# A change to a kernel

A Trainium2 kernel in raw Bass. Each change is traced through the code before it is run; then its result is given, and at the end why.

## The inputs

From the reference program:

~~~python
D_MODEL = 1024
BATCH = 1
SEQ = 256
DEPTH = 2
GRID_W = 64
CTX_LEN = 256
N_MIXERS = 3
N_MOD = 9
D_FF = 2816
MACARON_W = 0.5
NORM_EPS = 1e-6
NEG_INF = -1e9
DA_HEADS = 8
DA_HEAD_DIM = 64
DA_Q_BLOCK = 128
ROPE_BASE = 10000.0
ROPE_PAIRS = DA_HEAD_DIM // 4
NA_HEADS = 16
NA_HEAD_DIM = D_MODEL // NA_HEADS
NA_ROWS = 8
NA_COLS = 16
RW_HEAD = 64
RW_HEADS = D_MODEL // RW_HEAD
RW_DECAY_LORA = 64
RW_AAA_LORA = 64
RW_GATE_LORA = 160
RW_LN_EPS = 64e-5
RMS_EPS = 1e-6
Q_BLOCK = 128
MLA_HEADS = 4
MLA_NOPE = 64
MLA_ROPE = 32
MLA_V = 64
MLA_Q_LORA = 256
MLA_KV_LORA = 128
MLA_WIDTH = MLA_HEADS * MLA_V
ROPE_THETA = 10000.0
GDN_HEADS = 4
GDN_DK = 128
GDN_DV = 128
GDN_CONV = 4
GDN_CHUNK = 64
GDN_WIDTH = GDN_HEADS * GDN_DV
MOBA_HEADS = 4
MOBA_DH = 64
MOBA_BLOCK = 256
MOBA_TOPK = 3
MOBA_WIDTH = MOBA_HEADS * MOBA_DH
T5_BUCKETS = 32
T5_MAX_DIST = 2048
MIX_WIDTH = MLA_WIDTH + GDN_WIDTH + MOBA_WIDTH
IN_COLS = sum(IN_SIZES)
_drawn_inputs = setup_inputs
def setup_inputs(seed=0):
    out = dict(first_inputs(seed))
    for name, value in second_inputs(seed + 1).items():
        if name != "x":
            out[name + "_2"] = value
    return out
def setup_inputs(seed=0):
    import zlib
    import numpy as np
    out = dict(_drawn_inputs(seed))
    spreads = {}
    factors = {'da_subln_g': 3.15,
     'na_rpb': 5.884,
     'norm_w_2': 6.126,
     'mla_q_norm_2': 8.0,
     'mla_kv_norm_2': 8.0,
     'gdn_norm_w_2': 8.0,
     't5_table_2': 3.663,
     'final_norm_w_2': 2.808}
    for name, (base, spread) in spreads.items():
        noise = np.random.default_rng([zlib.crc32(name.encode()), seed]).standard_normal(out[name].shape)
        drawn = base * np.exp(spread * noise) if base else spread * noise
        out[name] = __import__('jax').numpy.asarray(drawn.astype(out[name].dtype))
    for name, factor in factors.items():
        out[name] = (out[name] * factor).astype(out[name].dtype)
    return out
~~~

## The kernel

This version passes the check below. Parts that the changes do not touch are left out, as marked.

~~~python
from contextlib import ExitStack, contextmanager
import numpy as np
import concourse.bass as bass
from concourse import mybir
F32 = mybir.dt.float32
F32R = mybir.dt.float32r
ALU = mybir.AluOpType
ACT = mybir.ActivationFunctionType
AX = mybir.AxisListType
P = 128
D = 1024
DC = D // P
CTX, SEQ = 256, 256
T = CTX + SEQ
TT = T // P
LAYERS = 2
N_MOD = 9
F = 2816
FC = F // P
F0 = 12
SLOT = DC * 256
EPS = 1e-6
ADA_N = 512
ADA_HEAD = 5
GRID_W = 64
ROWS = SEQ // GRID_W
NA_ROWS, NA_COLS = 8, 16
NA_H = 16
RPB_R, RPB_C = 2 * NA_ROWS - 1, 2 * NA_COLS - 1
SPAN = (ROWS - 1) * RPB_C + GRID_W
LAM_INIT = 0.2
NEG = -1e30
IN2 = 3752
MLA_H, NOPE, ROPE, MLA_QK = 4, 64, 32, 96
GH = 4
GN = GH * (SEQ // P)
LEVELS = 7
CONV = 4
TAB = 384
PAD = CONV - 1
CONST_COLS = {}
# ... lines 42 to 104 left out
CONSTS = _constants()
class Tally:
    def __init__(self):
        self.n, self.term = 0, None
    def up(self, k=1):
        self.n += k
        return self.now()
    def now(self):
        return self.n if self.term is None else self.term + self.n
class Banks(Tally):
    def __init__(self, first, count):
        super().__init__()
        self.first, self.count, self.turn = first, count, None
    def take(self):
        bank = self.first + self.n % self.count
        free = self.n // self.count
        if self.turn is not None:
            free = self.turn + free
        return bank, self.up(), free
# ... lines 124 to 126 left out
        before = [t.n for t, _ in tallies]
# ... lines 128 to 139 left out
def build(nc, A, out, const, tab_dram, rows_dram):
    with ExitStack() as ctx:
        def sb(name, shape):
            return ctx.enter_context(nc.sbuf_tensor(name, shape, F32))
        def sem(name):
            return ctx.enter_context(nc.semaphore(name))
        banks = ctx.enter_context(nc.psum_tensor("banks", [P, 8, 512], F32))
        psum = [banks[:, b, :] for b in range(8)]
        hT = sb("hT", [P, DC, T])
        with nc.sbuf_tensor("scratch", [P, 2 * DC * T], F32) as scratch:
            pass
        uR = ctx.enter_context(nc.sbuf_tensor("uR", [P, 2, DC, T], F32R))
        with nc.sbuf_tensor("gR", [P, 2, F0, T], F32R) as gR:
# ... lines 153 to 156 left out
        wh = ctx.enter_context(nc.sbuf_tensor("wh", [P, 2, SLOT], F32R))
        wl = ctx.enter_context(nc.sbuf_tensor("wl", [P, 2, SLOT], F32R))
# ... lines 159 to 163 left out
        lams = sb("lams", [P, 8])
        warm = sb("warm", [P, 1])
        stat = sb("stat", [P, 2, 32])
        diag = sb("diag", [P, T])
        half = sb("half", [P, 2, T])
        with nc.sbuf_tensor("ada_buf", [P, 768 + DC * ADA_N], F32) as ada_buf:
# ... lines 170 to 195 left out
        HH = NA_H // 2
# ... lines 197 to 199 left out
        def c(name):
            a, b = CONST_COLS[name]
            return cst[:, a:b]
# ... lines 203 to 211 left out
        def piece(store, n):
            at[0] += n
            return store[:, at[0] - n:at[0]]
        def three(ap, m):
            return ap.rearrange("p (m n) -> p m n", m=m)
        convin = three(piece(big, 12 * (SEQ + 4)), 12)
# ... lines 218 to 237 left out
        XT = three(piece(big, GN * P), GN)
        Ym = three(piece(big, GN * P), GN)
        LT = three(piece(big, GN * P), GN)
# ... lines 241 to 245 left out
        EG = three(piece(yflat, GH * P), GH)
# ... lines 247 to 256 left out
        def v_norm(l, g):
            return vec[:, 0, (l * 6 + g) * DC:(l * 6 + g + 1) * DC]
        V_C, V_CC, V_NW = 96, 104, 112
        V_FIN, V_SUB, V_Q, V_KV, V_GN = 72, 80, 81, 85, 87
# ... lines 261 to 296 left out
        var_ready = sem("var_ready")
        root_ready = sem("root_ready")
# ... lines 299 to 325 left out
        block = ctx.enter_context(nc.Block())
        def da_items():
            for h in range(8):
                for t in range(TT):
                    nk = CTX if t < CTX // P else T
                    yield dict(
                        q=[bigc[64 * j:64 * j + 64, h, t * P:t * P + P] for j in range(2)],
                        k=[bigc[64 * j:64 * j + 64, 8 + h, 0:nk] for j in range(2)], nk=nk, scale=0.125,
                        v=[vtok[:, kt, h * P:h * P + P] for kt in range(nk // P)], rows=(0, P), cols=t * P)
        def na_items():
            for h in range(NA_H):
                r = 64 * (h % 2)
                for t in range(SEQ // P):
                    yield dict(
                        q=[bigc[r:r + 64, h // 2, CTX + t * P:CTX + t * P + P]], k=[bigc[r:r + 64, 8 + h // 2, :]],
                        nk=T, scale=1.0, na=(h, t),
                        v=[vtok[:, kt, h * 64:h * 64 + 64] for kt in range(TT)], rows=(r, r + 64), cols=t * P)
        def mla_items():
            for h in range(MLA_H):
                r = 64 * (h % 2)
                for t in range(2):
                    nk = (t + 1) * P
                    yield dict(q=[mq[0:MLA_QK, h, t * P:t * P + P]], k=[mk[0:MLA_QK, h, 0:nk]], nk=nk, scale=1.0,
                               bias=brev[:, 4, P * (1 - t):P * (1 - t) + nk],
                               v=[mv[:, kt, h * 64:h * 64 + 64] for kt in range(t + 1)], rows=(r, r + 64), cols=t * P)
        def moba_items():
            for h in range(4):
                r = 64 * (h % 2)
                for t in range(2):
                    nk = (t + 1) * P
                    yield dict(q=[mbq[r:r + 64, h // 2, t * P:t * P + P]], k=[mbk[r:r + 64, h // 2, 0:nk]], nk=nk,
                               scale=1.0, bias=brev[:, h, P * (1 - t):P * (1 - t) + nk],
                               v=[mbv[:, kt, h * 64:h * 64 + 64] for kt in range(t + 1)], rows=(r, r + 64),
                               cols=t * P)
        def item_base(counter, n):
            counter[0] += n
            return counter[0] - n
        HY = [(0, 256), (256, 160), (416, 256)] + [(672 + 256 * b, 256) for b in range(8)] + \
             [(2720, 8), (2728, 256), (2984, 256), (3240, 256), (3496, 256)]
        STAGES = ["ada", "ffn00", "da", "ffn01", "ffn10", "na", "ffn11", "hy0", "hy1"]
        run = STAGES
        ADA_STAGES = ("ffn00", "ffn01", "ffn10")
        ADA_TAIL = [24, 27, 30, 33]
        ADA_TAIL_FIRST = 16
        DA_STEPS = range(-8, 37)
        def da_unit(n):
            g, i = divmod(n + 8, 8)
            return (g, i) if g < 4 else (4, None)
        def da_head(n, after):
            h, r = divmod(n - 3 - after, 4)
            return h if r == 0 and 0 <= h < 8 else None
        def da_products():
            plan, taken, full = {}, 0, 0
            def take(key, counted=1):
                nonlocal taken, full
                full += counted
                plan[key] = (taken % 2, taken // 2, full)
                taken += 1
# ... lines 384 to 396 left out
        GA = da_products()
        def ada_parts(st):
            return (False, True) if st == "ffn10" else (st in ADA_STAGES,) * 2
        SIZES = []
        for st in run:
# ... lines 402 to 408 left out
        U_BEFORE_NA = 5 * 2 * DC
        U_BEFORE_HY1 = U_BEFORE_NA + 2 * DC + 4
        @block.sync
        def _(sp):
# ... lines 413 to 437 left out
            def small_tables():
                sp.wait_ge(line_ready, 1)
                sp.dma_start(tab_dram, tline).then_inc(line_out, 16)
                sp.wait_ge(line_out, 16)
            nblk = Tally()
            def block_in(s, pairs):
                b = nblk.now()
                if not isinstance(b, int) or b >= 2:
                    sp.wait_ge(w_lo, b - 1)
                nblk.up()
                for dst, src in pairs:
                    sp.dma_start(dst, src).then_inc(w_in[s], 16)
# ... lines 450 to 471 left out
            def cut(view, b, width, c0=0):
                if isinstance(b, int):
                    return view[:, :, c0 + b * width:c0 + (b + 1) * width]
                return view[:, :, bass.ds(b * width + c0, width)]
            def slot_of(s, kc, width):
                return wraw[:, s, 0:kc * width].rearrange("p (k n) -> p k n", k=kc)
            def columns(view, kc, width, c0=0):
                m = kc // 2
                return lambda s, b: [(slot_of(s, kc, width)[:, 0:m], cut(view, b, width, c0)[:, 0:m]),
                                     (slot_of(s, kc, width)[:, m:kc], cut(view, b, width, c0)[:, m:kc])]
# ... lines 482 to 487 left out
                        def gates(s, b, k0=k0):
                            slot = wraw[:, s, :].rearrange("p (k a n) -> p k a n", k=DC, a=2)
                            return [(slot[:, :, a], cut(w1, b, P, k0 * P + a * F)) for a in range(2)]
# ... lines 491 to 532 left out
            sp.wait_ge(out_done, 16)
        def rep(ap, m):
            return bass.AP(tensor=ap.tensor, offset=ap.offset, ap=[ap.ap[0], [0, m], ap.ap[1]])
        def wide(ap, m):
            return bass.AP(tensor=ap.tensor, offset=ap.offset, ap=[ap.ap[0], ap.ap[1], [0, m]])
        def shape_of(st):
            return (CTX, [1]) if st in ("ffn11", "na") else (0, [0, 1])
        SUB = {"ffn00": (0, 0), "da": (0, 1), "ffn01": (0, 2), "ffn10": (1, 0), "na": (1, 1), "ffn11": (1, 2)}
        ident, flip, ones, upto = c("ident"), c("flip"), c("ones"), c("upto")
        STEPS = MLA_QK ** -0.5
        SPREAD_AT = [2, 5, 8, 11]
        @block.tensor
        def _(pe):
# ... lines 546 to 549 left out
            def ada_mul(w, landed, value, o=psum[6]):
                n = tl["ada"].now()
                tl["ada"].up()
                pe.wait_ge(landed, value)
                if not isinstance(n, int) or n:
                    pe.wait_ge(ada_rows, n)
                for k in range(DC):
                    for j in range(4):
                        ins = mm(o[32 * j:32 * j + 32, 0:P], sc[:, k, :], w[:, k, j * P:j * P + P],
                                 start=(k == 0), stop=(k == DC - 1))
                ins.then_inc(ada_full, 1)
            def ada_turn(o=psum[7]):
                n = tl["adat"].now()
                tl["adat"].up()
                pe.wait_ge(ada_rows, n + 1)
                if not isinstance(n, int) or n:
                    pe.wait_ge(ada_added, n)
                nc.tensor.transpose(o[:, 0:P], adarow, ident).then_inc(ada_turned, 1)
            def ada_next(carries):
                if carries:
                    n = tl["ada"].now()
                    before = ADA_HEAD + (len(ADA_TAIL) if tl["ada"].n > ADA_TAIL_FIRST else 0)
                    ada_mul(adaw[ADA_HEAD - 1], ada_in[ADA_HEAD - 1], n * 16 + 16 * (2 - before))
            def bank(pool, frees):
                b, full, free = pool.take()
                if not (isinstance(free, int) and free == 0):
                    pe.wait_ge(frees[b - pool.first], free)
                return psum[b]
            def gbank():
                return bank(gemm, gemm_free)
            def sbank():
                return bank(small, small_free)
            def stats(groups, nt):
                o = sbank()
                for g, parts in enumerate(groups):
                    for t in range(nt):
                        for k, a in enumerate(parts):
                            ins = mm(o[:, g * nt + t:g * nt + t + 1], a[:, t * P:t * P + P], ones[:, 0:1],
                                     start=(k == 0), stop=(k == len(parts) - 1))
                ins.then_inc(small_full, 1)
            def spread(n):
                pe.wait_ge(diag_ready, tl["diag"].up())
                o = sbank()
                mm(o[:, 0:n], ones, diag[:, 0:n], start=True, stop=True).then_inc(small_full, 1)
            def prenorm(c0):
                o = sbank()
                for k in range(DC):
                    pe.wait_ge(sq_ready, tl["sq"].up())
                    ins = mm(o[:, 0:T - c0], ones, yT[:, k, c0:T], start=(k == 0), stop=(k == DC - 1))
                ins.then_inc(small_full, 1)
            def postnorm(c0):
                pe.wait_ge(sum_ready, tl["sum"].up())
                stats([[sqsum[:, c0:T]]], (T - c0) // P)
                spread(T - c0)
                tl["sq"].up(DC)
            def product3(o, parts):
                for n, (a, b, wait) in enumerate(parts):
                    if wait is not None:
                        pe.wait_ge(*wait)
                    mm(o, a[0], b[0], start=(n == 0), stop=False)
                    mm(o, a[0], b[1], start=False, stop=False)
                    ins = mm(o, a[1], b[0], start=False, stop=(n == len(parts) - 1))
                return ins
            def weights(s, kc, width):
                pe.wait_ge(w_lo, tl["w"].up())
                return [w[:, s, 0:kc * width].rearrange("p (k n) -> p k n", k=kc) for w in (wh, wl)]
            def both(pair, *at):
                return [x[(slice(None), *at)] for x in pair]
            u2 = (uR[:, 0], uR[:, 1])
            g2 = (gR[:, 0], gR[:, 1])
            def out_proj(src, c0, kc, width, blocks, ready, r0):
                with repeat(pe, blocks // 4, (gemm, 4 * width // P), (tl["w"], 4)) as i:
                    for b in range(4):
                        w = weights(b % 2, kc, width)
                        for j in range(width // P):
                            o = gbank()
                            first = b == 0 and j == 0
                            product3(o[:, 0:T - c0],
                                     [(both(w, k, slice(j * P, j * P + P)), both(src, k, slice(c0, T)),
                                       (ready, r0 + k + 1) if first else None)
                                      for k in range(kc)]).then_inc(gemm_full, 1)
# ... lines 631 to 646 left out
                def turn(i, it):
                    pe.wait_ge(probn_ready, tl["probn"].up())
                    o = sbank()
                    for kt in range(it["nk"] // P):
                        ins = nc.tensor.transpose(o[:, kt * P:kt * P + P], probn[:, i % 2, kt * P:kt * P + P], ident)
                    ins.then_inc(small_full, 1)
                def values(i, it):
                    if i % 4 == 0:
                        b, full, free = opsum.take()
                        obank[0] = psum[b]
                        if opsum.n > 2:
                            pe.wait_ge(o_taken, opsum.n - 2)
                    pe.wait_ge(probT_ready, tl["probT"].up())
                    r0, r1 = it["rows"]
                    for kt, v in enumerate(it["v"]):
                        ins = mm(obank[0][r0:r1, it["cols"]:it["cols"] + P], v, probT[:, i % 2, kt, :],
                                 start=(kt == 0), stop=(kt == len(it["v"]) - 1))
                    ins.then_inc(pv_done, 1)
# ... lines 665 to 681 left out
                def ga(*key):
                    slot, before, _ = GA[key]
                    if before:
                        pe.wait_ge(ga_free[slot], before)
                    return psum[slot]
# ... lines 687 to 759 left out
                def step_v(k=1):
                    pe.wait_ge(v_hyb, tl["vh"].up(k))
                def step_a(k=1):
                    pe.wait_ge(a_act, tl["aa"].up(k))
# ... lines 764 to 884 left out
                def tiles(f):
                    o = gbank()
                    for h in range(GH):
                        pairs = f(h)
                        for k, (a, b) in enumerate(pairs):
                            ins = mm(o[:, h * P:h * P + P], a, b, start=(k == 0), stop=(k == len(pairs) - 1))
                    ins.then_inc(gemm_full, 1)
# ... lines 892 to 939 left out
            for st in run:
# ... lines 941 to 967 left out
                elif st == "da":
# ... lines 969 to 973 left out
                    postnorm(c0)
                elif st == "na":
                    prenorm(0)
                    u0 = tl["u"].n
# ... lines 978 to 990 left out
                    with repeat(pe, 2, (gemm, 8), (tl["w"], 2)) as i:
                        for s in range(2):
                            w = weights(s, DC, 256)
                            for t in range(TT):
                                o = gbank()
                                product3(o[:, 0:256], [(both(u2, k, slice(t * P, t * P + P)), both(w, k), None)
# ... lines 997 to 1002 left out
                    postnorm(c0)
                elif st.startswith("hy"):
                    hybrid(int(st[2]))
            prenorm(CTX)
            pe.wait_ge(v_hyb, tl["vh"].up())
            for t in range(2):
                for g in range(2):
                    o = gbank()
                    for j in range(4):
                        ins = nc.tensor.transpose(o[:, j * P:j * P + P],
                                                  bigc[:, 4 * g + j, CTX + t * P:CTX + t * P + P], ident)
                    ins.then_inc(gemm_full, 1)
        @block.scalar
        def _(act):
            gemm, small = Banks(0, 4), Banks(4, 2)
            own = Tally()
            tl = {k: Tally() for k in ("h", "var", "n", "g", "gm", "sq", "negm", "probn", "pv", "o", "vh", "aa", "head",
                                       "yadd", "w0", "w1", "split", "ada")}
            def do(ins, *signals):
                ins.then_inc(act_step, 1)
                act.wait_ge(act_step, own.up())
                for s in signals:
                    act.sem_inc(s, 1)
            A_ = nc.scalar.activation
            def product(pool=None):
                pool = pool or gemm
                b, full, _ = pool.take()
                act.wait_ge(gemm_full if pool is gemm else small_full, full)
                return psum[b], (gemm_free if pool is gemm else small_free)[b - pool.first]
            def ada_load(carries, n, i):
                if carries:
                    l, c = divmod(n, N_MOD * D // ADA_N)
                    act.dma_start(adaw[ADA_HEAD - 1], ada_cols[l][:, :, bass.ds(i * ADA_N + c * ADA_N, ADA_N)]).then_inc(ada_in[ADA_HEAD - 1], 16)
            def ada_out(o=psum[6], *free):
                n = tl["ada"].now()
                tl["ada"].up()
                act.wait_ge(ada_full, n + 1)
                if not isinstance(n, int) or n:
                    act.wait_ge(ada_turned, n)
                do(A_(adarow, o[:, 0:P], ACT.Copy), ada_rows, *free)
            def warm_root():
                do(A_(warm[:, :], c("ones")[:, 0:1], ACT.Sqrt))
            def root(n):
                act.wait_ge(var_ready, tl["var"].up())
                do(A_(stat[:, 0, 0:n], stat[:, 0, 0:n], ACT.Sqrt), root_ready)
            def root_wide(streams):
                for s in streams:
                    act.wait_ge(var_ready, tl["var"].up())
                    r = rstd[:, s * CTX:s * CTX + SEQ]
                    do(A_(r, r, ACT.Sqrt), root_ready)
            def squares(c0):
                for k in range(DC):
                    act.wait_ge(h_ready, tl["h"].up())
                    A_(yT[:, k, c0:T], hT[:, k, c0:T], ACT.Square).then_inc(sq_ready, 1)
            def shift(l, sub, streams):
                for k in range(DC):
                    for s in streams:
                        act.wait_ge(n_ready, tl["n"].up())
                        a = slice(s * CTX, s * CTX + SEQ)
                        A_(uR[:, 0, k, a], yT[:, k, a], ACT.Identity,
                           bias=mod[:, l, 3 * sub * DC + k, s:s + 1]).then_inc(uh_ready, 1)
            def lead(s, n=SLOT):
                act.wait_ge(gemm_full, gemm.now())
                act.wait_ge(w_in[s], tl["w0" if s == 0 else "w1"].up(32))
                tl["split"].up()
                do(A_(wh[:, s, 0:n], wraw[:, s, 0:n], ACT.Copy), w_hi)
            def lead_next():
                b = tl["split"].n
                if b < len(SIZES):
                    lead(b % 2, SIZES[b])
            def split_heads(c0):
                for k in range(DC):
                    split_head(k, c0)
            def split_head(k, c0):
                act.wait_ge(head_ready, tl["head"].up())
                A_(uR[:, 0, k, c0:T], bigc[:, k, c0:T], ACT.Copy).then_inc(uh_ready, 1)
            def attention(items, spread_at=()):
                items = list(items)
                def exps(i, it):
                    act.wait_ge(negm_ready, tl["negm"].up())
                    if i >= 2:
                        act.wait_ge(probn_ready, tl["probn"].now() + i - 1)
                    for j in range(len(it["q"])):
                        o, free = product()
                        do(A_(prob[:, i % 2, j, 0:it["nk"]], o[:, 0:it["nk"]], ACT.Exp, bias=negm[:, i % 2, 1, j:j + 1],
                              scale=it["scale"], accum_out=rsum[:, i % 2, 0, j:j + 1]), free)
                    act.sem_inc(exp_ready, 1)
                def turned(i, it):
                    o, free = product(small)
                    if i >= 2:
                        act.wait_ge(pv_done, tl["pv"].now() + i - 1)
                    nk = it["nk"]
                    do(A_(probT[:, i % 2, 0:nk // P, :], o[:, 0:nk].rearrange("p (a n) -> p a n", n=P), ACT.Copy),
                       free, probT_ready)
# ... lines 1097 to 1108 left out
                def tail_load(p):
                    l, m = divmod(ADA_TAIL_FIRST + p, N_MOD * D // ADA_N)
                    act.dma_start(adaw[-1],
                                  ada_cols[l][:, :, m * ADA_N:(m + 1) * ADA_N]).then_inc(ada_in[-1], 16)
# ... lines 1113 to 1161 left out
                def step_v(k=1):
                    act.wait_ge(v_hyb, tl["vh"].up(k))
# ... lines 1164 to 1244 left out
                def keep(dst):
                    o, free = product()
                    do(A_(dst, o[:, :].rearrange("p (a n) -> p a n", n=P), ACT.Copy), free, a_act)
# ... lines 1248 to 1278 left out
            for st in run:
                c0, streams = shape_of(st)
                if st in SUB:
                    l, sub = SUB[st]
                    squares(0 if st == "na" else c0)
                    root_wide([0, 1] if st == "na" else streams)
                    small.up()
                    shift(l, sub, [0, 1] if st == "na" else streams)
                if st.startswith("ffn"):
                    w = T - c0
                    one = "p (a n) -> p a n"
                    for part, kc in enumerate((F0, FC - F0)):
                        carries = ada_parts(st)[part]
                        ada, n0 = [(tl["ada"], 1)] if carries else [], tl["ada"].n
                        with repeat(act, kc // 2, (gemm, 4), (own, 6 + len(ada)), (tl["g"], 2), (tl["gm"], 2), (tl["w0"], 32),
                                    (tl["w1"], 32), (tl["split"], 2), *ada) as i:
                            ada_load(carries, n0, i)
                            for s in range(2):
# ... lines 1297 to 1302 left out
                                act.wait_ge(gm_ready, tl["gm"].up())
                                do(A_(gR[:, 0, bass.ds(i * 2 + s, 1), c0:T], half[:, s:s + 1, 0:w], ACT.Copy), gh_ready)
                            if carries:
                                ada_out()
                        if part == 0:
                            with repeat(act, 2, (gemm, 4), (own, 8), (tl["w0"], 64), (tl["w1"], 64),
                                        (tl["split"], 4)) as i:
                                for b in range(4):
                                    o, free = product()
                                    do(A_(yT[:, bass.ds(i * 4 + b, 1), c0:T], o[:, 0:w].rearrange(one, a=1), ACT.Copy),
                                       free)
                                    lead(b % 2)
                    warm_root()
                    for k in range(DC):
# ... lines 1317 to 1319 left out
                        lead_next()
                    root((T - c0) // P)
                    small.up(2)
                elif st in ("da", "na"):
                    if st == "da":
                        da_heads()
                    for which, q0 in enumerate((c0, 0) if st == "na" else ()):
                        with repeat(act, 2, (gemm, 4), (own, 6), (tl["w0"], 32), (tl["w1"], 32), (tl["split"], 2)) as i:
                            for s in range(2):
                                for j in range(2):
                                    o, free = product()
                                    do(A_(bigc[:, bass.ds(i * 4 + (8 * which + 2 * s + j), 1), q0:T],
                                          o[:, 0:T - q0].rearrange("p (a n) -> p a n", a=1), ACT.Copy,
                                          scale=0.125 if st == "na" and which == 0 else 1.0), free, qkv_ready)
                                lead(s)
                    if st == "na":
                        with repeat(act, 2, (gemm, 8), (own, 2), (tl["w0"], 32), (tl["w1"], 32), (tl["split"], 2)) as i:
                            for s in range(2):
                                gemm.up(4)
                                lead(s)
                        attention(na_items())
                        warm_root()
                        split_heads(c0)
                    for k in range(DC):
                        o, free = product()
                        do(A_(yT[:, k, c0:T], o[:, 0:T - c0], ACT.Copy))
                        do(A_(bigc[:, DC + k, c0:T], o[:, 0:T - c0], ACT.Square), free, sq_ready)
                        if k % 2 == 1:
                            lead_next()
                    root((T - c0) // P)
                    small.up(2)
                elif st.startswith("hy"):
                    hybrid(int(st[2]))
            squares(CTX)
            root_wide([1])
            small.up()
            for t in range(2):
                for g in range(2):
                    o, free = product()
                    do(A_(stage[:, t, g * 512:(g + 1) * 512], o[:, :], ACT.Copy), free)
            act.sem_inc(out_ready, 1)
        @block.vector
        def _(dve):
            gemm, small = Banks(0, 4), Banks(4, 2)
            own = Tally()
            tl = {k: Tally() for k in ("root", "silu", "exp", "pv", "aa", "sq", "split", "uh", "gh", "ada")}
            V = nc.vector
            def do(ins, *signals):
                ins.then_inc(vec_step, 1)
                dve.wait_ge(vec_step, own.up())
                for s in signals:
                    dve.sem_inc(s, 1)
            def product(pool=None):
                pool = pool or gemm
                b, full, _ = pool.take()
                dve.wait_ge(gemm_full if pool is gemm else small_full, full)
                return psum[b], (gemm_free if pool is gemm else small_free)[b - pool.first]
            def ada_add(o=psum[7], *free):
                n = tl["ada"].now()
                tl["ada"].up()
                dve.wait_ge(ada_turned, n + 1)
                m = mods[:, 4 * n:4 * n + 4, :] if isinstance(n, int) else mods[:, bass.ds(n * 4, 4), :]
                do(V.tensor_tensor(m, m, o[:, 0:P].rearrange("p (a n) -> p a n", n=32)[:, :, 0:2], ALU.add),
                   ada_added, *free)
            def coef_in(l, sub):
                m = mod[:, l]
                do(stt(coefA[:, 3 * l + sub], m[:, (3 * sub + 1) * DC:(3 * sub + 2) * DC, :], 1.0,
                       wide(v_norm(l, 2 * sub), 2), ALU.add, ALU.mult))
            def coef_out(l, sub):
                m = mod[:, l]
                do(stt(coefG[:, 3 * l + sub], m[:, (3 * sub + 2) * DC:(3 * sub + 3) * DC, :], 1.0 if sub == 1 else 0.5,
                       wide(v_norm(l, 2 * sub + 1), 2)))
            def norm_stats(n, means):
                o, free = product(small)
                for a, b, inv, eps in means:
                    do(V.tensor_scalar(stat[:, 0, a:b], o[:, a:b], inv, eps, ALU.mult, ALU.add))
                dve.sem_inc(free, 1)
                dve.sem_inc(var_ready, 1)
                dve.wait_ge(root_ready, tl["root"].up())
                do(V.reciprocal(stat[:, 1, 0:n], stat[:, 0, 0:n]))
            def diagonal(a, nt):
                do(V.tensor_tensor(diag[:, 0:nt * P].rearrange("p (a n) -> p a n", n=P), rep(ident, nt),
                                   wide(stat[:, 1, a:a + nt], P), ALU.mult), diag_ready)
            def spread(a, nt):
                diagonal(a, nt)
                return product(small)
            def spreads(firsts, nt, use):
                for n, a in enumerate(firsts):
                    if n == 0:
                        diagonal(a, nt)
                    r, free = product(small)
                    if n + 1 < len(firsts):
                        diagonal(firsts[n + 1], nt)
                    use(n, r, free)
            def stt(out_, in0, scalar, in1, op0=ALU.mult, op1=ALU.mult):
                return V.scalar_tensor_tensor(out=out_, in0=in0, scalar=scalar, in1=in1, op0=op0, op1=op1)
            def stream_norm(c0, streams):
                o, free = product(small)
                for s in streams:
                    a = s * CTX
                    do(V.tensor_scalar(rstd[:, a:a + SEQ], o[:, a - c0:a - c0 + SEQ], 1.0 / D, EPS, ALU.mult, ALU.add),
                       var_ready)
                dve.sem_inc(free, 1)
                for s in streams:
                    dve.wait_ge(root_ready, tl["root"].up())
                    r = rstd[:, s * CTX:s * CTX + SEQ]
                    do(V.reciprocal(r, r))
            def prenorm(i6, c0, streams):
                stream_norm(c0, streams)
                l, sub = i6 // 3, i6 % 3
                parts = [(k, s) for k in range(DC) for s in streams]
                for n in range(len(parts) + 2):
                    if n < len(parts):
# ... lines 1433 to 1441 left out
            def rest(s, n=SLOT):
                dve.wait_ge(w_hi, tl["split"].up())
                do(V.tensor_tensor(wl[:, s, 0:n], wraw[:, s, 0:n], wh[:, s, 0:n].bitcast(F32), ALU.subtract), w_lo)
            def rest_next():
                b = tl["split"].n
                if b < len(SIZES):
                    rest(b % 2, SIZES[b])
            def residual(i6, c0, streams, chunks, squares):
                for k in range(DC):
                    chunks(k)
# ... lines 1452 to 1465 left out
                for k in range(DC + 1):
                    if k < DC:
                        for s in streams:
                            a = slice(s * CTX, s * CTX + SEQ)
                            stt(yT[:, k, a], yT[:, k, a], coefG[:, i6, k, s:s + 1],
                                r[:, s * CTX - c0:s * CTX - c0 + SEQ]).then_inc(vec_step, 1)
                            scaled.append(own.up())
                    if k:
                        dve.wait_ge(vec_step, scaled[k * len(streams) - 1])
                        V.tensor_tensor(hT[:, k - 1, c0:T], hT[:, k - 1, c0:T], yT[:, k - 1, c0:T],
                                        ALU.add).then_inc(h_ready, 1)
                dve.sem_inc(free, 1)
            def split_heads(k, c0):
                dve.wait_ge(uh_ready, tl["uh"].up())
                V.tensor_tensor(uR[:, 1, k, c0:T], bigc[:, k, c0:T], uR[:, 0, k, c0:T].bitcast(F32),
                                ALU.subtract).then_inc(on_ready, 1)
            def attention(items, take, spread_at=(), use=None):
                items = list(items)
                def turns(i):
                    return small.n + i + sum(j < i for j in spread_at)
                def table(i, it):
                    h, t = it["na"]
                    if i >= 2:
                        dve.wait_ge(gemm_full, gemm.n)
                    m = maskb[:, t, :].rearrange("p (r n) -> p r n", r=ROWS)
                    raw = rawb[t][h // HH][:, h % HH, 0:1]
                    raw = bass.AP(tensor=raw.tensor, offset=raw.offset, ap=[raw.ap[0], [RPB_C, ROWS], [1, GRID_W]])
                    do(V.tensor_tensor(m, raw, rep(c("win"), ROWS), ALU.mult))
                    do(V.tensor_tensor(m, m, rep(c("notwin"), ROWS), ALU.add), bias_ready)
                def peak(i, it):
                    for j in range(len(it["q"])):
                        o, _ = product()
                        do(V.reduce_max(negm[:, i % 2, 0, j:j + 1], o[:, 0:it["nk"]], AX.X))
                    n = len(it["q"])
                    do(V.tensor_scalar(negm[:, i % 2, 1, 0:n], negm[:, i % 2, 0, 0:n], -it["scale"], None, ALU.mult),
                       negm_ready)
                def normalise(i, it):
                    n, nk, b = len(it["q"]), it["nk"], i % 2
                    dve.wait_ge(exp_ready, tl["exp"].up())
                    do(V.reciprocal(rsum[:, b, 1, 0:n], rsum[:, b, 0, 0:n]))
                    if i >= 2:
                        dve.wait_ge(small_full, turns(i - 2) + 1)
                    if n == 2:
                        do(V.tensor_scalar(lams[:, 5:6], rsum[:, b, 1, 1:2], lams[:, 4:5], None, ALU.mult))
                        do(V.tensor_scalar(prob[:, b, 1, 0:nk], prob[:, b, 1, 0:nk], lams[:, 5:6], None, ALU.mult))
                        do(stt(probn[:, b, 0:nk], prob[:, b, 0, 0:nk], rsum[:, b, 1, 0:1], prob[:, b, 1, 0:nk],
                               ALU.mult, ALU.add), probn_ready)
# ... lines 1513 to 1515 left out
                def output(i):
                    if i % 4 == 3:
                        dve.wait_ge(pv_done, tl["pv"].now() + i + 1)
                        take(i // 4, psum[6 + obank[0] % 2])
                        obank[0] += 1
                if "na" in items[0]:
                    table(0, items[0])
                    table(1, items[1])
                peak(0, items[0])
                for i, it in enumerate(items):
                    if i + 2 < len(items) and "na" in it:
                        table(i + 2, items[i + 2])
                    if i + 1 < len(items):
# ... lines 1529 to 1542 left out
            def da_heads():
                items = list(da_items())
                exp0, pv0 = tl["exp"].n, tl["pv"].n
                for n in DA_STEPS:
# ... lines 1547 to 1552 left out
                    if 0 <= n < len(items):
                        b, nk = n % 2, items[n]["nk"]
                        dve.wait_ge(exp_ready, exp0 + n + 1)
                        do(V.reciprocal(rsum[:, b, 1, 1:2], rsum[:, b, 0, 1:2]))
                        do(stt(lams[:, 5:6], rsum[:, b, 1, 1:2], lams[:, 4:5], sums1[:, n:n + 1]))
                        if n >= 2:
                            dve.wait_ge(tr_full, n - 1)
                        do(stt(probn[:, b, 0:nk], prob[:, b, 1, 0:nk], lams[:, 5:6], prob[:, b, 0, 0:nk], ALU.mult, ALU.add),
                           probn_ready)
                    h = da_head(n, 5)
                    if h is not None:
                        slot, _, full = GA["spread", h]
                        dve.wait_ge(ga_full, full)
                        do(stt(bigc[:, h, :], bigc[:, h, :], lams[:, 6:7], psum[slot]), ga_free[slot], head_ready)
                    h = da_head(n, 2)
                    if h is not None:
                        dve.wait_ge(pv_done, pv0 + 4 * h + 4)
                        do(V.tensor_copy(bigc[:, h, :], psum[7]), o_taken, o_ready)
                    h = da_head(n, 4)
                    if h is not None:
                        dve.wait_ge(root_ready, tl["root"].up())
                        do(V.reciprocal(stat[:, 1, 0:TT], stat[:, 0, 0:TT]))
                        diagonal(0, TT)
                    if i is not None:
                        if 2 <= i < 6:
                            slot, _, full = GA["rot", n]
                            x = bigc[:, 8 * (i // 4) + 2 * g + i % 2, CTX:T]
                            dve.wait_ge(ga_full, full)
                            do(V.tensor_tensor(half[:, 0, 0:SEQ], psum[slot][:, 0:SEQ], c("sin"), ALU.mult), ga_free[slot])
                            do(V.tensor_tensor(x, x, c("cos"), ALU.mult))
                            do(V.tensor_tensor(x, x, half[:, 0, 0:SEQ], ALU.add), rope_ready)
                        if i >= 4:
                            slot, _, full = GA["unit", n]
                            dve.wait_ge(ga_full, full)
                            do(V.tensor_copy(vtok[:, i - 4, g * 256:g * 256 + 256], psum[slot][:, 0:256]), ga_free[slot], v_ready)
                        if i in (1, 3, 7):
                            rest_next()
                    h = da_head(n, 3)
                    if h is not None:
                        slot, _, full = GA["stats", h]
                        es = sums1[:, h * TT:(h + 1) * TT]
                        do(stt(es, es, EPS, es))
                        dve.wait_ge(ga_full, full)
                        do(stt(stat[:, 0, 0:TT], psum[slot][:, 0:TT], 1.0 / P, es, ALU.mult, ALU.add), ga_free[slot], var_ready)
                    for h in range(8):
                        if n == max(24 + h, 4 * h + 8):
# ... lines 1599 to 1606 left out
            def hybrid(l):
                def step_a(k=1):
                    dve.wait_ge(a_act, tl["aa"].up(k))
# ... lines 1610 to 1621 left out
                def convolve(k):
                    for j in range(CONV):
                        w = vec[:, 3, (l * CONV + j) * 12 + k:(l * CONV + j) * 12 + k + 1]
                        x = convin[:, k, j:j + SEQ]
                        if j == 0:
                            do(V.tensor_scalar(cvo[:, k, :], x, w, None, ALU.mult))
                        else:
                            do(stt(cvo[:, k, :], x, w, cvo[:, k, :], ALU.mult, ALU.add))
                for n in range(len(HY)):
                    if 3 <= n <= 8:
                        o, free = product()
                        do(V.tensor_copy(convin[:, 2 * (n - 3):2 * (n - 3) + 2, PAD:PAD + SEQ],
                                         o[:, :].rearrange("p (a n) -> p a n", a=2)), free)
                    elif n == 11:
                        o, free = product()
                        do(V.tensor_copy(gs[:, 0:2, :], o[:, 0:16].rearrange("p (a n) -> p a n", a=2)), free)
                    elif n == 14:
                        o, free = product()
                        do(V.tensor_copy(mbv, o[:, :].rearrange("p (a n) -> p a n", a=2)), free)
# ... lines 1641 to 1646 left out
                def g2(j):
                    return gs[:, j, :].rearrange("p (a n) -> p a n", a=2)
                do(V.tensor_tensor(g2(3), ab, rep(galog[:, l, 1, :], 2), ALU.add))
                do(V.tensor_scalar(gs[:, 4, :], gs[:, 3, :], -1.0, None, ALU.mult))
                do(V.tensor_scalar(gs[:, 5, :], gs[:, 3, :], 0.0, None, ALU.max))
# ... lines 1652 to 1686 left out
                def take(k, o):
                    gate = (mgate if k < 2 else cgate)[:, k % 2, :]
                    do(V.tensor_tensor(yc[:, (0, 1, 6, 7)[k], :], o[:, 0:SEQ], gate, ALU.mult), o_taken)
                def scale_qk(p, r, free):
                    x = cvo[:, 2 * p:2 * p + 2, :]
                    do(stt(x, x, P ** -0.5 if p < 2 else 1.0, r[:, :].rearrange("p (a n) -> p a n", a=2)), free, v_hyb)
# ... lines 1693 to 1711 left out
                for t in range(2):
                    o, free = product()
                    x = LT[:, 4 * t:4 * t + 4, :]
                    do(V.tensor_tensor(x, o[:, :].rearrange("p (a n) -> p a n", n=P), DTm[:, 4 * t:4 * t + 4, :],
                                       ALU.mult), free)
                    do(V.tensor_tensor(x, x, rep(c("strict"), 4), ALU.mult))
                dve.sem_inc(v_hyb, 1)
                for t in range(2):
# ... lines 1720 to 1726 left out
                dve.sem_inc(v_hyb, 1)
                do(V.tensor_tensor(Xm, Ym, rep(c("low0"), GN), ALU.mult))
                do(stt(Xm, Xm, -1.0, rep(ident, GN), ALU.mult, ALU.add))
                gemm.up(2)
                step_a(2)
                def level(m):
                    a = CONST_COLS["lowT"][0] + m * P
                    return rep(cst[:, a:a + P], GN)
                do(V.tensor_tensor(XT, LT, level(0), ALU.mult))
                do(stt(XT, XT, -1.0, rep(ident, GN), ALU.mult, ALU.add))
                do(V.tensor_tensor(LmT, LT, level(1), ALU.mult), v_hyb)
                for m in range(1, LEVELS):
# ... lines 1739 to 1758 left out
                step_a(2)
                norm_stats(8, [(0, 8, 1.0 / P, EPS)])
                def rest_of(k):
                    dve.wait_ge(uh_ready, tl["uh"].up())
                    V.tensor_tensor(uR[:, 1, k:k + 2, CTX:T], yc[:, k:k + 2, :],
                                    uR[:, 0, k:k + 2, CTX:T].bitcast(F32), ALU.subtract).then_inc(u_ready, 1)
                def scale_out(p, r, free):
                    x = oraw[:, 2 * p:2 * p + 2, :]
                    do(stt(x, x, vec[:, 1, V_GN + l:V_GN + l + 1], r[:, :].rearrange("p (a n) -> p a n", a=2)), free)
                    do(V.tensor_tensor(yc[:, 2 + 2 * p:4 + 2 * p, :], x, gz[:, 2 * p:2 * p + 2, :], ALU.mult), v_hyb)
                spreads([0, 4], 4, scale_out)
                for k in (0, 6, 2, 4):
                    rest_of(k)
                for b in range(4):
                    o, free = product()
                    x = hT[:, 2 * b:2 * b + 2, CTX:T]
                    do(V.tensor_tensor(x, x, o[:, :].rearrange("p (a n) -> p a n", a=2), ALU.add), free, h_ready,
                       h_ready)
                    rest_next()
            dve.sem_inc(g_ready, 2)
            do(V.memset(ada_buf[:, 0:DC * 32], 0.0))
            do(V.memset(t5w[0:32, 4:5], 0.0))
            do(V.memset(t5w[32:33, :], 1.0), t5_set)
            o, free = product(small)
            for j, r in enumerate((128, 89, 72, 96)):
                do(V.tensor_copy(vec[:, j, 0:r], o[:, j * P:j * P + r]))
            dve.sem_inc(free, 1)
            dve.sem_inc(vec_ready, 1)
            for l in range(LAYERS):
                do(V.tensor_copy(mod[:, l], wide(vec[:, 1 + l, 0:N_MOD * DC], 2)))
            for k in range(DC):
                o, free = product()
                do(V.tensor_copy(hT[:, k, :], o[:, :]), free, h_ready)
            o, free = product(small)
            do(V.tensor_copy(tline, o[0:5, 0:TAB]), free, line_ready)
            dve.wait_ge(lam_in, 16)
            for j in range(2):
                do(V.tensor_tensor_reduce(half[:, 0, 0:64], lamv[:, 128 * j:128 * j + 64],
                                          lamv[:, 128 * j + 64:128 * j + 128], 1.0, 0.0, ALU.mult, ALU.add,
                                          lams[:, j:j + 1]))
            dve.sem_inc(lam_exp, 1)
            dve.wait_ge(lam_exp, 2)
            do(V.tensor_tensor(lams[:, 4:5], lams[:, 3:4], lams[:, 2:3], ALU.subtract))
            do(V.tensor_scalar(lams[:, 4:5], lams[:, 4:5], -LAM_INIT, None, ALU.add))
            do(V.tensor_scalar(lams[:, 6:7], vec[:, 1, V_SUB:V_SUB + 1], 1.0 - LAM_INIT, None, ALU.mult))
            for n in range(ADA_HEAD - 1):
                ada_add()
            coef_in(0, 0)
            for b in range(2):
                rest_next()
            for st in run:
                c0, streams = shape_of(st)
                if st in SUB:
                    l, sub = SUB[st]
                    both = st == "na"
                    prenorm(3 * l + sub, 0 if both else c0, [0, 1] if both else streams)
                    tl["sq"].up(DC)
                if st.startswith("ffn"):
                    w = T - c0
                    for part, kc in enumerate((F0, FC - F0)):
                        ada = [(tl["ada"], 1)] if ada_parts(st)[part] else []
                        with repeat(dve, kc // 2, (gemm, 4), (own, 6 + len(ada)), (tl["silu"], 2), (tl["gh"], 2),
                                    (tl["split"], 2), *ada) as i:
                            for s in range(2):
# ... lines 1823 to 1830 left out
                                dve.wait_ge(gh_ready, tl["gh"].up())
                                k = bass.ds(i * 2 + s, 1)
                                do(V.tensor_tensor(gR[:, 1, k, c0:T], half[:, s:s + 1, 0:w],
                                                   gR[:, 0, k, c0:T].bitcast(F32), ALU.subtract), g_ready)
# ... lines 1835 to 1839 left out
                    if st == "ffn00":
                        coef_out(0, 0)
                        coef_in(0, 1)
                        coef_out(0, 1)
                    elif st == "ffn01":
                        for sb_ in range(2):
                            coef_in(1, sb_)
                        coef_out(1, 0)
                    elif st == "ffn10":
                        ada_add()
                        coef_out(1, 1)
                        coef_in(1, 2)
                        coef_out(1, 2)
                    def add(k):
                        o, free = product()
                        do(V.tensor_tensor(yT[:, k, c0:T], yT[:, k, c0:T], o[:, 0:w], ALU.add), free, y_added)
                    residual(3 * l + sub, c0, streams, add, sqT)
                elif st in ("da", "na"):
                    if st == "da":
# ... lines 1859 to 1874 left out
                        def take(k, o):
                            do(V.tensor_copy(bigc[:, k, CTX:T], o[:, 0:SEQ]), o_taken, head_ready)
# ... lines 1877 to 1886 left out
INS = ["x", "c", "ctx", "c_ctx", "ada_w", "ada_b", "norm_g", "ffn_w_in", "ffn_w_out", "da_w_in", "da_w_out",
# ... lines 1888 to 1890 left out
def kernel(**inputs):
# ... lines 1892 to 1895 left out
    for name in INS:
        a = np.ascontiguousarray(inputs[name])
        arrays[f"in_{name}"] = a
        A[name] = nc.dram_tensor(f"in_{name}", a.shape, F32, kind="ExternalInput").ap()
    arrays["in_constants"] = CONSTS
    const = nc.dram_tensor("in_constants", CONSTS.shape, F32, kind="ExternalInput").ap()
    tab = nc.dram_tensor("distance_lines", (5, TAB), F32).ap()
    out = nc.dram_tensor("out_rows", (1, SEQ, D), F32, kind="ExternalOutput").ap()
    rows = nc.dram_tensor("adaln_rows", (LAYERS, 2, N_MOD * D), F32).ap()
# ... lines 1905 to 1908 left out
~~~

## The check

Each version is built for the chip and then run in the instruction-level simulator with its race detector on. The run must end, and the outputs must be finite and agree with the reference within bounds. A version can fail by a data race, a semaphore race, a deadlock, NaN or inf, wrong values, a read of memory that it has not written, or a refusal by the build. The simulator fills memory that was never written with NaN and refuses most reads of bytes that still belong to an earlier tile.

## Change 1, to the kernel above

~~~diff
--- before.py
+++ after.py
@@ -1044,7 +1044,6 @@
                 do(A_(warm[:, :], c("ones")[:, 0:1], ACT.Sqrt))
             def root(n):
                 act.wait_ge(var_ready, tl["var"].up())
-                do(A_(stat[:, 0, 0:n], stat[:, 0, 0:n], ACT.Sqrt), root_ready)
             def root_wide(streams):
                 for s in streams:
                     act.wait_ge(var_ready, tl["var"].up())
@@ -1358,6 +1357,23 @@
                     o, free = product()
                     do(A_(stage[:, t, g * 512:(g + 1) * 512], o[:, :], ACT.Copy), free)
             act.sem_inc(out_ready, 1)
+        @block.gpsimd
+        def _(pool):
+            def root(n):
+                pool.wait_ge(var_ready, var.up())
+                nc.gpsimd.tensor_tensor(stat[:, 1, 0:n], stat[:, 0, 0:n], bass.AP(tensor=warm.tensor if hasattr(warm,'tensor') else warm, offset=0, ap=[[1,P],[0,n]]), ALU.pow).then_inc(root_ready, 1)
+            var = Tally()
+            for st in run:
+                c0, streams = shape_of(st)
+                if st in SUB:
+                    var.up(len([0, 1] if st == "na" else streams))
+                    if st == "da":
+                        for h in range(8):
+                            root(TT)
+                    root((T - c0) // P)
+                elif st.startswith("hy"):
+                    var.up()
+                    root(4); root(16); root(8)
         @block.vector
         def _(dve):
             gemm, small = Banks(0, 4), Banks(4, 2)
@@ -1396,7 +1412,6 @@
                 dve.sem_inc(free, 1)
                 dve.sem_inc(var_ready, 1)
                 dve.wait_ge(root_ready, tl["root"].up())
-                do(V.reciprocal(stat[:, 1, 0:n], stat[:, 0, 0:n]))
             def diagonal(a, nt):
                 do(V.tensor_tensor(diag[:, 0:nt * P].rearrange("p (a n) -> p a n", n=P), rep(ident, nt),
                                    wide(stat[:, 1, a:a + nt], P), ALU.mult), diag_ready)
@@ -1571,7 +1586,6 @@
                     h = da_head(n, 4)
                     if h is not None:
                         dve.wait_ge(root_ready, tl["root"].up())
-                        do(V.reciprocal(stat[:, 1, 0:TT], stat[:, 0, 0:TT]))
                         diagonal(0, TT)
                     if i is not None:
                         if 2 <= i < 6:
~~~

### Trace

1. The diff, hunk by hunk.
 - Scalar `root(n)`: the in-place `Sqrt` of `stat[:, 0, 0:n]` and its `root_ready` increment go; the `var_ready` wait stays.
 - New `@block.gpsimd`: its own `root(n)` waits on `var_ready`, runs `tensor_tensor` with `ALU.pow` from `stat[:, 0, 0:n]` and a broadcast of `warm` into `stat[:, 1, 0:n]`, and increments `root_ready`. A `Tally` called `var` counts through `run`.
 - Vector `norm_stats`: the reciprocal of `stat[:, 0]` into `stat[:, 1]` goes.
 - Vector `da_heads`: the same reciprocal, over TT = 4 columns, goes.
 No PSUM bank is touched.

2. What the old pair computed. `norm_stats` writes `stat[:, 0, a:b]` as `o * inv + eps`, a variance v. The scalar engine made sqrt(v), the vector engine made 1/sqrt(v) in `stat[:, 1]`, and `diagonal` spreads `stat[:, 1, a:a + nt]`. The replacement therefore has to give v to the power -0.5, so the exponent operand needs -0.5 in every partition.

3. Operand shapes. `warm = sb("warm", [P, 1])` is F32 with a row of one element. The pattern `[[1,P],[0,n]]` at offset 0 steps one row per partition in dim 0 and repeats that one element n times. That is a legal SBUF operand whose partitions come from dim 0. For n = 4, 2, 8 or 16 the input, exponent and output all have shape [128, n]. All three live in SBUF, so the rule that GPSIMD has no PSUM access is respected. The Trainium skill does not say whether GPSIMD's `tensor_tensor` accepts `pow`; a refusal there stays possible but unproved.

4. Semaphore count, first trips. Does the pool's `var` name the right increment? In ffn00, `shape_of` gives `(0, [0, 1])`. `stream_norm` increments `var_ready` twice, to 2, and the scalar `root_wide` answers with `root_ready` 1 and 2. The pool does `var.up(2)`, then `root(4)` waits for 3. The post-norm's increment is the third, and the pool raises `root_ready` to 3. The inner lines of `residual` are partly left out, but the scalar side calls `root((T - c0) // P)` once there, and the vector's `norm_stats` waits once per root. The counts agree.

5. A middle trip: da. After ffn00 the count is 3. The prenorm brings it to 5. Eight heads follow at 6 to 13, each incremented at `da_head(n, 3)` and awaited at `da_head(n, 4)`; the post-norm is 14. The pool runs eight `root(TT)` calls and one `root(4)`. Heads are four steps apart and the wait comes one step after the increment, so two head variances are never outstanding. This closes on `h if r == 0 and 0 <= h < 8 else None`.

6. Last trips. For na and ffn11, c0 = 256 and n = 2; na uses two streams in its prenorm, and the pool's expression has the same condition. In hy stages the pool counts one prenorm and then 4, 16 and 8 columns. Only `norm_stats(8, [(0, 8, 1.0 / P, EPS)])` is printed; the other hybrid calls are left out, so 4 and 16 cannot be confirmed. The final prenorm is `root_wide([1])` on the scalar queue and needs no pool trip.

7. Two producers of `root_ready`. Can a scalar increment meet a wait meant for the pool's? The next `root_wide` waits for a later `var_ready`, which the vector issues only after its wait on the current `root_ready`. In ffn00, `root_ready` 4 cannot come before the vector saw 3. The scalar's bare wait in `root` changes nothing about that order. The printed order shows no semaphore race.

8. Order on `stat`. `norm_stats` waits for each write through `do` before `dve.sem_inc(var_ready, 1)`, so the pool reads finished bytes. The pool's increment is attached to its instruction, and GPSIMD completion for a write means the data landed in SBUF, by the Trainium skill's GPSIMD Engine Reference. `diagonal` follows the `root_ready` wait. The vector's next write to `stat[:, 0]` also follows that wait, and `diagonal` is itself drained by `do` before another variance is announced. No race on `stat` appears.

9. Removed waits. The two removed reciprocals each took an `own.up()` and a `vec_step` wait; the scalar `Sqrt` took one on `act_step`. The targets come from running tallies on the same queue, and no printed `repeat` body encloses these calls, so no later target is left too high.

10. Who writes `warm`, and with what? The only printed writer is `do(A_(warm[:, :], c("ones")[:, 0:1], ACT.Sqrt))` in `warm_root`. Its input is the column of `ones`, which the matmul sums in `stats` and `prenorm` use as unit weights; its result is sqrt(1) = 1. The diff adds no write of -0.5. In ffn00 `warm_root()` runs before the scalar's post-norm squares, and `do` waits for it to land. The `sq_ready` producers there are partly left out, but the matmul that yields the variance follows the scalar's post-norm work. `warm` was initialised by then.

11. The first pool trip in numbers. At `var_ready` = 3, `stat[:, 0, 0:4]` holds v + 1e-6 and the exponent is 1.0. The output is v, where the old path gave v to the power -0.5. For v = 0.25 the factor is 0.25 instead of 2; for v = 4 it is 4 instead of 0.5. The two agree only at v = 1. `residual` then multiplies `yT` by `coefG` and this spread, and adds it into `hT`.

12. Does a later line undo it? The same occurs for each da head, each post-norm and the hybrid norms. In ffn01 and beyond `warm_root` writes 1 again. A prenorm rescales the whole of `hT`, but it does not restore the wrong mixture of `hT` and `yT`. The final output comes from that residual through `squares(CTX)`.

13. Does it turn non-finite? In the post-norm v is a positive mean plus an epsilon, so power 1 is finite. The prenorm is intact and bounds each sublayer's input. The hybrid is the doubtful place: wrongly scaled keys pass through the triangular inverse over `LEVELS` = 7, and large keys could grow there. The key magnitudes depend on unseen weights, so overflow is possible, not shown.

14. Weighing. The exponent of 1 instead of -0.5 is certain on every schedule and corrupts the first post-norm. A build refusal of `pow` on this engine, or overflow in the hybrid, would come under another heading, but neither follows from the printed lines. The forecast is finite, wrong outputs.

Verdict before the run: it gives wrong values (chance of passing: 3 in 100).

### Result

The version produced NaN or inf.

~~~text
NonfiniteError: banks has 9 nonfinite elements, 0.01373291015625%
~~~

## Trying a fix

Steps 10 and 11 found the fault: the exponent read from `warm` is 1. The 9 nonfinite elements in `banks` are likely the overflow step 13 left open. A repair must supply -0.5; an immediate in the pool's `root` mends every norm and needs no cell or new wait.

~~~diff
--- before.py
+++ after.py
@@ -1362,5 +1362,5 @@
             def root(n):
                 pool.wait_ge(var_ready, var.up())
-                nc.gpsimd.tensor_tensor(stat[:, 1, 0:n], stat[:, 0, 0:n], bass.AP(tensor=warm.tensor if hasattr(warm,'tensor') else warm, offset=0, ap=[[1,P],[0,n]]), ALU.pow).then_inc(root_ready, 1)
+                nc.gpsimd.tensor_scalar(stat[:, 1, 0:n], stat[:, 0, 0:n], -0.5, None, ALU.pow).then_inc(root_ready, 1)
             var = Tally()
             for st in run:
~~~

Each variance plus its epsilon is raised to -0.5 into `stat[:, 1]`, the value that the removed square root and reciprocal gave, and the pool no longer reads `warm` while the scalar engine may rewrite it. The semaphore counts stay as they were. The risks are a refusal of `pow` in `tensor_scalar` on this engine, and a hybrid trip count or a lost ordering from the scalar engine that the nonfinite values hid. Passing is likely. Chance of passing: 80 in 100.

The patched version was refused by the build.

~~~text
AssertionError: tensor_scalar on nc.gpsimd: op0=pow and op1=bypass must each be one of bypass, add, subtract, mult, max, min, is_equal, is_gt, is_ge, is_le, is_lt, the Pool engine's TENSOR_SCALAR op set (neuron-cc: NCC_IXCG966 "Instruction engine check failed (Pool)"; a bit-vector op pair is a Vector-engine-only form there, NCC_IBIR766). not_equal and the bit-vector ops run on nc.vector.tensor_scalar; divide, pow, mod and abs_max on neither engine's tensor_scalar
  line 1919, in kernel: build(nc, A, out, const, tab, rows)
  line 1360, in build: @block.gpsimd
  line 1373, in _: root((T - c0) // P)
  line 1364, in root: nc.gpsimd.tensor_scalar(stat[:, 1, 0:n], stat[:, 0, 0:n], -0.5, None, ALU.pow).then_inc(root_ready, 1)
~~~

### A second try, on top of the first

The first try's patch fell short: its cause was not tested, because the build stopped at the new instruction. The message refuses `op0=pow` in `tensor_scalar` on the Pool engine and says that neither engine's `tensor_scalar` takes `pow`, so an immediate exponent is closed. The failing version's `tensor_tensor` with `ALU.pow` was built and run to a value check, so that form serves and needs -0.5 in memory on every partition. `warm[:, :]` cannot hold it, because `warm_root` writes 1 there again and again. A second column of `warm` can: `warm_root` is kept to the first one, and the vector engine fills the second at its start. `do` waits for that write before any `var_ready` increment, so the pool's existing wait covers it; a memset on the pool would need its own wait.

~~~diff
--- before.py
+++ after.py
@@ -163,5 +163,5 @@
         coefG = sb("coefG", [P, 6, DC, 2])
         lams = sb("lams", [P, 8])
-        warm = sb("warm", [P, 1])
+        warm = sb("warm", [P, 2])
         stat = sb("stat", [P, 2, 32])
         diag = sb("diag", [P, T])
@@ -1042,5 +1042,5 @@
                 do(A_(adarow, o[:, 0:P], ACT.Copy), ada_rows, *free)
             def warm_root():
-                do(A_(warm[:, :], c("ones")[:, 0:1], ACT.Sqrt))
+                do(A_(warm[:, 0:1], c("ones")[:, 0:1], ACT.Sqrt))
             def root(n):
                 act.wait_ge(var_ready, tl["var"].up())
@@ -1362,5 +1362,6 @@
             def root(n):
                 pool.wait_ge(var_ready, var.up())
-                nc.gpsimd.tensor_scalar(stat[:, 1, 0:n], stat[:, 0, 0:n], -0.5, None, ALU.pow).then_inc(root_ready, 1)
+                w = warm[:, 1:2]
+                nc.gpsimd.tensor_tensor(stat[:, 1, 0:n], stat[:, 0, 0:n], bass.AP(tensor=w.tensor, offset=w.offset, ap=[w.ap[0], [0, n]]), ALU.pow).then_inc(root_ready, 1)
             var = Tally()
             for st in run:
@@ -1792,4 +1793,5 @@
             dve.sem_inc(g_ready, 2)
             do(V.memset(ada_buf[:, 0:DC * 32], 0.0))
+            do(V.memset(warm[:, 1:2], -0.5))
             do(V.memset(t5w[0:32, 4:5], 0.0))
             do(V.memset(t5w[32:33, :], 1.0), t5_set)
~~~

The pool reads -0.5 from a cell that is written once and ordered before its first wait, so every norm that goes through the pool's `root` gets the power -0.5 through an instruction form that was already built and run. `warm` grows by 4 bytes per partition, which could matter only if the space is full. The extra `do` lies outside any `repeat`. A left-out use of `warm`, or an ordering fault that the nonfinite values hid, remains possible; passing is more likely. Chance of passing: 80 in 100.

The patched version passed the check.

The pass confirms that -0.5 read from memory cures the fault; the pool still computes the power, so the change is kept (the patched version was not run on a chip). Where the nonfinite values arose remains a guess at left-out lines. That an immediate "mends every norm" proved false: the build refused it. That the scalar engine may rewrite `warm` during the pool's read rests on left-out lines: each printed `warm_root` comes after a `root_wide` of its stage, whose `var_ready` the vector engine gives only after it has seen the pool's earlier `root_ready`.

## Why change 1 failed

The rule comes from the code's arithmetic: a power replaces a square root and a reciprocal only if its exponent operand holds -0.5. Before the change `Sqrt` and `reciprocal` needed no such operand, so what `warm` held did not matter; in the printed lines it was only the target of the square root in `warm_root`. A chip would compute with the same wrong exponent, so its results would be harmed; not run.

The trace in hindsight. Steps 10 and 11 reached the cause. Step 14 chose the wrong outcome: it ranked wrong outputs first because they were certain, though the run must first stay finite on the way.

Step 13 saw a possible path and dropped it: "overflow is possible, not shown". It named the hybrid as the doubtful place but made no estimate of the growth there. The printed `scale_qk` multiplies q and k by the spread. If the left-out statistics are plain sums of squares, a key of length a becomes a cubed instead of 1, and a product of two keys grows as a to the sixth. `XT`, `LT` and `LEVELS = 7` suggest an inverse built from such products. Lengths well above 1 could then give explosive growth, though no message names the hybrid.

The refusal that step 3 left open did not occur for `tensor_tensor`; it came for `tensor_scalar`. The patched version keeps `ALU.pow` in `tensor_tensor` on the same engine and builds. It also keeps the calls with 4, 16 and 8 columns, of which step 6 could not confirm the first two.

To carry over. When a change replaces a square root and reciprocal by a power, find the written value of the exponent operand. If it is wrong, follow the unnormalised factor into any repeated product, such as a triangular inverse, before choosing between finite wrong values and overflow.
